# A change to a kernel

A Trainium2 kernel in Tile. Each change is traced through the code before it is run; then its result is given, and at the end why.

## The inputs

From the reference program:

~~~python
D_MODEL = 1024
BATCH = 1
SEQ = 512
DEPTH = 1
DEC_BATCH = 8
DEC_SEQ = 16
PAST_LEN = 256
CHUNK = 64
EPS = 1e-6
D_INNER = 2 * D_MODEL
SSD_HEAD_DIM = 64
SSD_HEADS = D_INNER // SSD_HEAD_DIM
SSD_GROUPS = 8
SSD_HPG = SSD_HEADS // SSD_GROUPS
SSD_STATE = 128
CONV_WIDTH = 4
CONV_DIM = D_INNER + 2 * SSD_GROUPS * SSD_STATE
SSD_NORM_GROUP = D_INNER // SSD_GROUPS
POOL_WINDOWS = (2, 4, 8, 16)
POOL_GROUPS = len(POOL_WINDOWS)
D_POOL = D_MODEL
POOL_GROUP_DIM = D_POOL // POOL_GROUPS
POOL_HIST = max(POOL_WINDOWS) - 1
D_FF = 4 * D_MODEL
N_BRANCH = 2
SPLIT_Z = D_INNER
SPLIT_XBC = SPLIT_Z + CONV_DIM
SPLIT_DT = SPLIT_XBC + SSD_HEADS
SPLIT_POOL = SPLIT_DT + D_POOL
D_IN_PROJ = SPLIT_POOL + N_BRANCH * D_MODEL
kernel_name = 'hybrid_ssd_pool_streaming_encoder_step'
~~~

The reference program's inputs, by name, type and shape:

~~~text
x_prompt: float32 [1, 512, 1024]
x_sample: float32 [8, 16, 1024]
state_ssm: float32 [1, 8, 32, 64, 128]
state_conv: float32 [1, 8, 3, 4096]
state_pool: float32 [1, 8, 15, 1024]
c_prompt: float32 [1, 1024]
c_sample: float32 [8, 1024]
w_ada: float32 [1, 1024, 6144]
b_ada: float32 [1, 6144]
g_pre_mix: float32 [1, 1024]
g_post_mix: float32 [1, 1024]
g_pre_mlp: float32 [1, 1024]
g_post_mlp: float32 [1, 1024]
w_in: float32 [1, 1024, 9248]
conv_w: float32 [1, 4, 4096]
conv_b: float32 [1, 4096]
dt_bias: float32 [1, 32]
a_log: float32 [1, 32]
d_skip: float32 [1, 32]
g_ssd_norm: float32 [1, 2048]
w_ssd_out: float32 [1, 2048, 1024]
w_pool_group: float32 [1, 4, 256, 256]
pool_scale: float32 [1, 1024]
w_o: float32 [1, 1024, 1024]
w_up: float32 [1, 1024, 4096]
w_down: float32 [1, 4096, 1024]
~~~

## The kernel

This version passes the check below. Parts that the changes do not touch are left out, as marked.

~~~python
from contextlib import ExitStack
import concourse.bass as bass
import concourse.tile as tile
from concourse import mybir
from concourse._compat import with_exitstack
F32 = mybir.dt.float32
F32R = mybir.dt.float32r
I32 = mybir.dt.int32
AF = mybir.ActivationFunctionType
ALU = mybir.AluOpType
PSUM = bass.MemoryType.PSUM
DRAM = bass.MemoryType.DRAM
D = 1024
DI = 2048
CD = 4096
NPROJ = 9248
DFF = 4096
EPS = 1e-6
NT = 5
TOK = 640
C_XBC = 2048
C_DT = 6144
C_POOL = 6176
C_GA = 7200
C_GB = 8224
CONST_PARTS = ("ident", "i4", "up", "us", "smp", "sms", "ones", "bm", "b4", "rc", "par")
def _const_layout():
    widths = dict(ident=128, i4=32, up=128, us=128, smp=128, sms=128, ones=128, bm=8, b4=4, rc=64, par=2)
    lay, o = {}, 0
    for n in CONST_PARTS:
        lay[n] = (o, o + widths[n])
        o += widths[n]
    return lay, o
CL, CW = _const_layout()
def _const_array():
# ... lines 36 to 40 left out
    parts = dict(
        ident=s == l, i4=(s % 32) == np.arange(32)[None, :], up=s <= l, us=(s <= l) & same, smp=s > l, sms=(s > l) & same,
        ones=np.ones((128, 128)), bm=(s // 16) == np.arange(8)[None, :],
        b4=((s // 16) % 4) == np.arange(4)[None, :], rc=np.broadcast_to(rc, (128, 64)),
        par=((s // 16) % 2) == np.arange(2)[None, :],
    )
# ... lines 47 to 54 left out
):
    nc = tc.nc
    V, S, T, G, Y = nc.vector, nc.scalar, nc.tensor, nc.gpsimd, nc.sync
    xin = [x_prompt[0, 128 * t:128 * (t + 1), :] for t in range(4)] + [x_sample.rearrange("b s d -> (b s) d")]
    yout = [y_prompt[0, 128 * t:128 * (t + 1), :] for t in range(4)] + [y_sample.rearrange("b s d -> (b s) d")]
    pp = ctx.enter_context(tc.tile_pool(name="persist", bufs=1))
    wp = ctx.enter_context(tc.tile_pool(name="weights", bufs=1))
    dp = ctx.enter_context(tc.tile_pool(name="scratch", bufs=1, space=DRAM))
    psb = ctx.enter_context(tc.tile_pool(name="psb", bufs=2, space=PSUM))
    pss = ctx.enter_context(tc.tile_pool(name="pss", bufs=4, space=PSUM))
    ident = pp.tile([128, 128], F32, name="ident")
    ada = pp.tile([128, 48, 9], F32, name="ada")
    cT = pp.tile([128, 8, 32], F32, name="cT")
    S1 = pp.tile([128, 8, 9], F32, name="S1")
    S2 = pp.tile([128, 8, 9], F32, name="S2")
    colf = pp.tile([128, 120], F32, name="colf")
    BADA, GPM, GPL, CB, GSN, PSC = 0, 48, 56, 64, 96, 112
    acs_d = dp.tile([5, 32, 128], F32, name="acs_d")
    dec_d = dp.tile([16, 2, 8], F32, name="dec_d")
    ms_d = dp.tile([8, 640], F32, name="ms_d")
    rs_d = dp.tile([8, 640], F32, name="rs_d")
    yg_d = dp.tile([16, 128, 640], F32, name="yg_d")
    ta_d = dp.tile([8, 128, 640], F32, name="ta_d")
    yp_d = dp.tile([8, 128, 640], F32, name="yp_d")
    bf_d = dp.tile([8, 128, 640], F32, name="bf_d")
    g_d = dp.tile([2, 9, 1024], F32, name="g_d")
    def bank(name):
        return pss.tile([128, 512], F32, tag="s", name=name)
    def big(name):
        return psb.tile([128, 1024], F32, tag="big", name=name)
    def raw(src, name, shape=None):
        r = wp.tile([128, 2048], F32, tag="raw", name=name, bufs=2)
        v = r if shape is None else r.rearrange(shape[0], **shape[1])
        if isinstance(src, (list, tuple)):
            for d, s in src:
                Y.dma_start(v[d], s)
        else:
            Y.dma_start(v, src)
        return v
    ring = {"n": 0, "extra": None}
    spare = {"slots": []}
    def split(src, shape, kw, first=True):
# ... lines 97 to 99 left out
        elif ring["extra"] is not None and ring["n"] % 5 == 3:
            h = ring["extra"].tile([128, 1024], F32R, tag="wxh", name="wxh", bufs=1).rearrange(shape, **kw)
            l = ring["extra"].tile([128, 1024], F32R, tag="wxl", name="wxl", bufs=1).rearrange(shape, **kw)
        else:
            h = wp.tile([128, 1024], F32R, tag="wh", name="wh", bufs=4).rearrange(shape, **kw)
            l = wp.tile([128, 1024], F32R, tag="wl", name="wl", bufs=4).rearrange(shape, **kw)
# ... lines 106 to 109 left out
    KF = ("p (k f) -> p k f", dict(k=8))
    def raw_cols(w, c0, name, n=256, k0=0):
        if n == 256:
            return raw(w[128 * k0:128 * k0 + 1024, c0:c0 + 256].rearrange("(k p) f -> p k f", p=128), name, KF)
        r = wp.tile([128, 2048], F32, tag="raw", name=name, bufs=2)
        v = r[:, :8 * n].rearrange("p (k f) -> p k f", k=8)
        Y.dma_start(v, w[128 * k0:128 * k0 + 1024, c0:c0 + n].rearrange("(k p) f -> p k f", p=128))
        return v
    def split_k(r3, i, first=True):
        return split(r3[:, :, 128 * i:128 * (i + 1)], *KF, first=first)
    PS0 = 256
    def reg(ps, g):
        return ps[:, 256:512] if g == 0 else ps[:, 512:896]
    def fmm(ps, w, act, ks, first, last, groups=(0, 1)):
        wh, wl = w
        (ah, al) = act
        n = len(ks)
        for i, (kw, ka) in enumerate(ks):
            for j, (ww, aa) in enumerate(((wh, ah), (wh, al), (wl, ah))):
                for g in groups:
                    T.matmul(reg(ps, g), ww[:, kw, :], aa[g][:, ka, :],
                             start=first and i == 0 and j == 0, stop=last and i == n - 1 and j == 2)
    def fmm_parts(parts, w, act, g):
        for k in range(8):
            for j, (ww, aa) in enumerate(((w[0], act[0]), (w[0], act[1]), (w[1], act[0]))):
                T.matmul(parts[g], ww[:, k, :], aa[g][:, k, :], start=k == 0 and j == 0, stop=k == 7 and j == 2)
    K8 = [(k, k) for k in range(8)]
    def tmp(tag, name):
        return pp.tile([128, 640], F32, tag=tag, name=name, bufs=2)
    def act_tiles(name):
        h = [pp.tile([128, 8, 256], F32R, tag="ah0", name=name + "h0"), pp.tile([128, 8, 384], F32R, tag="ah1", name=name + "h1")]
        l = [pp.tile([128, 8, 256], F32R, tag="al0", name=name + "l0"), pp.tile([128, 8, 384], F32R, tag="al1", name=name + "l1")]
        return h, l
    def tok_cols(a, t):
        return a[0][:, :, 128 * t:128 * (t + 1)] if t < 2 else a[1][:, :, 128 * (t - 2):128 * (t - 1)]
    def put(pair, k, src, tmp=None):
        h, l = pair
        for g, sl in ((0, slice(0, 256)), (1, slice(256, 640))):
            S.copy(h[g][:, k, :], src[:, sl])
            V.tensor_tensor(l[g][:, k, :], src[:, sl], h[g][:, k, :].bitcast(F32), ALU.subtract)
    def rsqrt(pool, m, shape, dst, tag):
        full = [40, 128] if tag[:2] == "nr" else shape
        y = pool.tile(full, F32, tag=tag[:2] + "y", name=tag + "y", bufs=1)[0:shape[0]]
        a = pool.tile(full, F32, tag=tag[:2] + "a", name=tag + "a", bufs=1)[0:shape[0]]
        V.tensor_scalar(y.bitcast(I32), m.bitcast(I32), 1, None, ALU.logical_shift_right)
        V.tensor_scalar(y.bitcast(I32), y.bitcast(I32), -1, 0x5F3759DF, ALU.mult, ALU.add)
        for it in range(3):
            V.tensor_tensor(a, y, y, ALU.mult)
            V.scalar_tensor_tensor(a, a, -0.5, m, ALU.mult, ALU.mult)
            V.scalar_tensor_tensor(dst if it == 2 else y, a, 1.5, y, ALU.add, ALU.mult)
    def rsqrt_col(pool, ssq, dst, tag, t):
        w = pool.tile([128, 8], F32, tag=tag, name=f"{tag}{t}", bufs=2)
# ... lines 162 to 175 left out
    cp = es_c.enter_context(tc.tile_pool(name="cssd", bufs=1))
    cst = cp.tile([128, CW], F32, name="cst")
    def K(n):
        return cst[:, CL[n][0]:CL[n][1]]
    colw = cp.tile([128, 128], F32, name="colw")
    dsk = cp.tile([128, 16], F32, name="dsk")
    scT = cp.tile([128, 32, 24], F32, name="scT")
    dts = cp.tile([128, NT, 32], F32, name="dts")
    dA = cp.tile([128, NT, 32], F32, name="dA")
    nacs = cp.tile([128, NT, 32], F32, name="nacs")
    dte = cp.tile([128, NT, 32], F32, name="dte")
    dcb = cp.tile([128, 4, 32], F32, name="dcb")
    dS = cp.tile([128, 16, 8], F32, name="dS")
    eo = cp.tile([128, 2, 32], F32, name="eo")
    bc32 = cp.tile([128, 3, 32], F32, name="bc32")
    es_p = ExitStack()
    pr = es_p.enter_context(tc.tile_pool(name="prologue", bufs=1))
    c9 = pr.tile([72, 128], F32, name="c9")
# ... lines 194 to 196 left out
    rowf = pr.tile([120, 128], F32, name="rowf")
    for o, a, n in ((BADA, b_ada, 48), (GPM, g_pre_mix, 8), (GPL, g_pre_mlp, 8), (CB, conv_b, 32), (GSN, g_ssd_norm, 16), (PSC, pool_scale, 8)):
        Y.dma_start(rowf[o:o + n, :], a.rearrange("o (n p) -> (o n) p", p=128))
    wdt = pr.tile([128, 8, 32], F32, name="wdt")
    Y.dma_start(wdt, w_in[0, :, C_DT:C_DT + 32].rearrange("(k p) f -> p k f", p=128))
    xt = []
    for t in range(NT):
        xx = pr.tile([128, 1024], F32, name=f"x{t}")
# ... lines 205 to 207 left out
    for b in range(4):
        ww = []
        for i in range(2):
            w = pr.tile([128, 8, 256], F32, tag="wada", name=f"wada0_{b}{i}", bufs=4) if b != 3 else None
            ww.append((w, w_ada[0, :, 1024 * i + 256 * b:1024 * i + 256 * (b + 1)].rearrange("(k p) f -> p k f", p=128)))
        ada_w.append(ww)
    roww = pr.tile([128, 128], F32, name="roww")
    for i, a in enumerate((dt_bias, a_log, d_skip)):
        G.dma_start(bc32[:, i, :], a[0].partition_broadcast(128))
    spr = pr.tile([120, 1024], F32, name="spr")
    G.dma_start(spr, state_pool.rearrange("o b k c -> (o b k) c"))
    ct = pr.tile([72, 128], F32, name="ct")
    S.activation(ct, c9, AF.Tanh, scale=0.5)
    V.scalar_tensor_tensor(ct, ct, 1.0, c9, ALU.add, ALU.mult)
    V.tensor_scalar(ct, ct, 0.5, None, ALU.mult)
# ... lines 223 to 233 left out
    def ada_steps(name, c0, n, pool, tag, gidx=None, gcols=0, g0=0):
        st = {}
        kr = 2048 // (4 * n)
        def step(k):
            if k == 0:
                st["ps"] = bank(f"ada{name}")
            if k % kr == 0:
                st["w"] = raw(w_ada[0, 128 * k:128 * (k + kr), c0:c0 + 4 * n].rearrange("(k p) f -> p k f", p=128), f"wada{name}_{k}",
                              ("p (k f) -> p k f", dict(k=kr)))
            if k == 0 and gidx is not None:
                st["bb"], st["bh"] = tmp("tA", f"bg{name}"), tmp("tB", f"bh{name}")
                for i in range(gcols // n):
# ... lines 246 to 248 left out
            for cg in range(4):
                T.matmul(st["ps"][32 * cg:32 * cg + 32, 0:n], cT[:, k, :], st["w"][:, k % kr, n * cg:n * (cg + 1)],
                         start=k == 0, stop=k == 7, tile_position=(0, 32 * cg))
        def fin():
            rows = st["rows"] = pool.tile([128, 640], F32, tag=tag, name=f"adarow{name}", bufs=2)[:, 0:n]
            S.copy(rows, st["ps"][:, 0:n])
            if gidx is not None:
                for i in range(gcols // n):
                    pr_ = slice(32 * (g0 + i), 32 * (g0 + i) + 9)
                    V.tensor_tensor(rows[pr_, :], rows[pr_, :], st["bb"][pr_, 0:n], ALU.add)
                    V.tensor_tensor(rows[pr_, :], rows[pr_, :], st["bh"][pr_, 0:n], ALU.mult)
                    G.dma_start(g_d[gidx, :, n * i:n * (i + 1)], rows[pr_, :])
        def fin2():
            rows = st["rows"]
            nj = n // 128
            pt = bank(f"adaT{name}")
            for j in range(nj):
                T.transpose(pt[:, 128 * j:128 * (j + 1)], rows[:, 128 * j:128 * (j + 1)], ident)
            sl = slice(c0 // 128, c0 // 128 + 4 * nj)
            V.tensor_tensor(
                ada[:, sl, :].rearrange("p (c j) r -> p c j r", j=nj),
                pt[:, 0:n].rearrange("p (j c r) -> p c j r", j=nj, r=32)[:, :, :, 0:9],
                colf[:, sl].rearrange("p (c j) -> p c j", j=nj).unsqueeze(3).broadcast_to([128, 4, nj, 9]), ALU.add)
        import functools
        return [functools.partial(step, k) for k in range(8)] + [fin, fin2]
    ssq = pr.tile([128, NT], F32, name="ssq")
    rst = pr.tile([128, NT], F32, name="rst")
    for t in range(NT):
        junk = pr.tile([128, 1024], mybir.dt.bfloat16, tag="junk", name=f"junk{t}", bufs=1)
        S.activation(junk, xt[t], AF.Square, accum_out=ssq[:, t:t + 1])
    V.tensor_scalar(ssq, ssq, 1.0 / D, EPS, ALU.mult, ALU.add)
    rsqrt(pr, ssq, [128, NT], rst, "n0")
    for t in range(NT):
        V.tensor_scalar(xt[t], xt[t], rst[:, t:t + 1], None, ALU.mult)
    POOL_ORDER = (0, 1, 2, 3)
    uh, ul = act_tiles("u")
    u = (uh, ul)
    spT = []
    for q in range(2):
        ps = bank(f"spT{q}")
        for i in range(4):
            c = 4 * q + i
            T.transpose(ps[:, 120 * i:120 * (i + 1)], spr[:, 128 * c:128 * (c + 1)], ident[0:120, 0:120])
        sp_ = tmp("tB", f"spT{q}")[:, 0:480]
        S.copy(sp_, ps[:, 0:480])
        spT.append(sp_.rearrange("p (i r) -> p i r", r=120))
    adap = {}
    def ada_load(b):
        for i, (w, src) in enumerate(ada_w[b]):
            if w is None:
                ada_w[b][i] = (raw(src, f"wada0_3{i}", KF), src)
            else:
                Y.dma_start(w, src)
    def ada_mm(b):
        ps = adap[b] = bank(f"ada0{b}")
        for k in range(8):
            for cg in range(4):
                T.matmul(ps[32 * cg:32 * cg + 32, 0:128], cT[:, k, :], ada_w[b][cg // 2][0][:, k, 128 * (cg % 2):128 * (cg % 2) + 128],
                         start=k == 0, stop=k == 7, tile_position=(0, 32 * cg))
        rows = adap[b, "r"] = pr.tile([128, 128], F32, tag="rows", name=f"rows{b}", bufs=2)
        S.copy(rows, ps[:, 0:128])
    def ada_cols(b):
        ps, rows = adap.pop(b), adap.pop((b, "r"))
        T.transpose(ps[:, 128:256], rows, ident)
        for i in range(2):
            sl = slice(8 * i + 2 * b, 8 * i + 2 * b + 2)
            V.tensor_tensor(ada[:, sl, :], ps[:, 128 + 64 * i:192 + 64 * i].rearrange("p (c r) -> p c r", r=32)[:, :, 0:9],
                            colf[:, sl].unsqueeze(2).broadcast_to([128, 2, 9]), ALU.add)
        kb = slice(2 * b, 2 * b + 2)
        V.scalar_tensor_tensor(S1[:, kb, :], ada[:, 8 + 2 * b:10 + 2 * b, :], 1.0,
                               colf[:, GPM + 2 * b:GPM + 2 * b + 2].unsqueeze(2).broadcast_to([128, 2, 9]), ALU.add, ALU.mult)
        uu = pr.tile([128, 2, 640], F32, tag="uu", name=f"uu{b}", bufs=1)
        for i in range(2):
            k = 2 * b + i
            V.tensor_scalar(uu[:, i, 0:512], xT[:, k, 0:512], S1[:, k, 0:1], ada[:, k, 0:1], ALU.mult, ALU.add)
        u4 = uu[:, :, 512:640].rearrange("p k (b s) -> p k b s", b=8)
        V.tensor_tensor(u4, xT[:, kb, 512:640].rearrange("p k (b s) -> p k b s", b=8),
                        S1[:, kb, 1:9].unsqueeze(3).broadcast_to([128, 2, 8, 16]), ALU.mult)
        V.tensor_tensor(u4, u4, ada[:, kb, 1:9].unsqueeze(3).broadcast_to([128, 2, 8, 16]), ALU.add)
        for g, sl in ((0, slice(0, 256)), (1, slice(256, 640))):
            S.copy(uh[g][:, kb, :], uu[:, :, sl])
            V.tensor_tensor(ul[g][:, kb, :], uu[:, :, sl], uh[g][:, kb, :].bitcast(F32), ALU.subtract)
    def dt_part(b, k):
        for j, aa in enumerate((uh, ul)):
            for t in range(4):
                T.matmul(dps[32 * t:32 * t + 32, 0:128], wdt[:, k, :], tok_cols(aa, t)[:, k, :].bitcast(F32),
                         start=k == 0 and j == 0, stop=k == 7 and j == 1, tile_position=(0, 32 * t))
            T.matmul(dps4[32 * b:32 * b + 32, 0:128], wdt[:, k, :], tok_cols(aa, 4)[:, k, :].bitcast(F32),
                     start=k == 2 * b and j == 0, stop=k == 2 * b + 1 and j == 1, tile_position=(0, 32 * b))
    ada_load(0)
    ada_load(1)
    r3 = raw_cols(w_in[0], C_POOL + 256 * POOL_ORDER[0], "wp_first")
    ada_mm(0)
    xT = pr.tile([128, 8, 640], F32, name="xT")
    for k in range(8):
# ... lines 344 to 359 left out
    S.copy(xT[:, 4:8, 512:640], ps.rearrange("p (k n) -> p k n", k=4))
    dps, dps4 = bank("dtp"), bank("dtp4")
    pps, pw = {}, {}
    for i in range(2):
# ... lines 364 to 383 left out
    dtT = tmp("tA", "dtT")
    S.copy(dtT[:, 0:128], dps[:, 0:128])
    S.copy(dtT[:, 128:256], dps4[:, 0:128])
    ps = bank("dtt")
    T.transpose(ps[:, 0:128], dtT[:, 0:128], ident)
    T.matmul(ps[:, 128:160], dtT[:, 128:256], K("i4"), start=True, stop=True)
    dx = cp.tile([128, NT, 32], F32, name="dx")
    V.tensor_tensor(dx, ps[:, 0:160].rearrange("p (t h) -> p t h", t=NT),
                    bc32[:, 0, :].unsqueeze(1).broadcast_to([128, NT, 32]), ALU.add)
    V.tensor_copy(dsk[0:64, :], bc32[0:64, 2, 0::2])
    V.tensor_copy(dsk[64:128, :], bc32[64:128, 2, 1::2])
    Y.dma_start(cst[:, 160:CW], consts[:, 160:CW])
    es_p.close()
    es_p = ExitStack()
    pr = es_p.enter_context(tc.tile_pool(name="pooling", bufs=1))
    e = pr.tile([128, NT, 32], F32, name="spe")
    S.activation(e, dx, AF.Abs)
    S.activation(e, e, AF.Exp, scale=-1.0)
    q = pr.tile([128, NT, 32], F32, name="spq")
    s2 = pr.tile([128, NT, 32], F32, name="sps")
# ... lines 404 to 413 left out
    ea = pr.tile([128, 32], F32, name="ea")
    S.activation(ea, bc32[:, 1, :], AF.Exp)
    V.scalar_tensor_tensor(dA, dts, -1.0, ea.unsqueeze(1).broadcast_to([128, NT, 32]), ALU.mult, ALU.mult)
    dAp, dAs = dA[:, 0:4, :], dA[:, 4, :]
    def csum(name, mp, ms):
        ps = bank(name)
        T.matmul(ps[:, 0:128], K(mp), dAp, start=True, stop=True)
        T.matmul(ps[:, 128:160], K(ms), dAs, start=True, stop=True)
        return ps[:, 0:160].rearrange("p (t h) -> p t h", t=NT)
    def dt_sums():
        acs_ps = csum("acs", "up", "us")
        S.activation(nacs, acs_ps, AF.Copy, scale=-1.0)
        es = pr.tile([128, 32], F32, name="es")
        S.activation(es, acs_ps[:, 4, :], AF.Exp)
        V.tensor_tensor(eo, es.unsqueeze(1).broadcast_to([128, 2, 32]), K("par").unsqueeze(2).broadcast_to([128, 2, 32]), ALU.mult)
        S.activation(dte, csum("dte", "smp", "sms"), AF.Exp)
        ps = bank("tot")
        T.matmul(ps[:, 0:128], K("ones"), dAp, start=True, stop=True)
        S.activation(dcb, ps[:, 0:128].rearrange("p (t h) -> p t h", t=4), AF.Exp)
        acsT = pr.tile([32, 640], F32, name="acsT")
        psa, psc = bank("acsTa"), bank("acsTb")
        for t in range(4):
            T.matmul(psa[0:32, 128 * t:128 * (t + 1)], dA[:, t, :], K("up"), start=True, stop=True)
        T.matmul(psc[0:32, 0:128], dAs, K("us"), start=True, stop=True)
        T.matmul(psc[0:32, 128:136], dAs, K("bm"), start=True, stop=True)
        S.copy(acsT[:, 0:512], psa[0:32, :])
        S.copy(acsT[:, 512:640], psc[0:32, 0:128])
        decr = pr.tile([32, 8], F32, name="decr")
        S.activation(decr, psc[0:32, 128:136], AF.Exp)
        G.dma_start(acs_d.rearrange("t h l -> h t l"), acsT.rearrange("h (t l) -> h t l", t=NT))
        G.dma_start(dec_d.rearrange("q j b -> (q j) b"), decr)
        for j in range(2):
            G.dma_start(dS[64 * j:64 * (j + 1)], dec_d[:, j, :].partition_broadcast(64))
    wpl = pr.tile([128, 2048], F32, name="wpl")
    wplv = wpl.rearrange("p (g k f) -> p g k f", g=4, k=2)
    Y.dma_start(wplv, w_pool_group[0].rearrange("g (k p) f -> p g k f", p=128))
    npo = pr.tile([120, 1024], F32, name="npo")
    npp = pr.tile([15, 1024], F32, name="npp")
    pms = {}
    def p_post(ft):
        gi, i = divmod(ft, 2)
        w = (2, 4, 8, 16)[gi]
        if i == 0:
            pms[gi] = tuple([pr.tile([128, 2, n], F32R, tag=f"pm{c}{z}", name=f"pm{c}{z}_{gi}", bufs=2) for z, n in enumerate((256, 384))] for c in "hl")
        ps = pps.pop(ft)
        pv = ps[:, PS0:PS0 + 640].rearrange("p (b s) -> p b s", s=16)
        pb = pr.tile([128, 40, 31], F32, tag="pb", name=f"pb{ft}", bufs=2)
# ... lines 461 to 465 left out
        while step < w:
            lo2 = 15 - (w - 2 * step)
            nx = pr.tile([128, 40, 31], F32, tag="ps", name=f"psum{ft}_{step}", bufs=2)
            V.tensor_tensor(nx[:, :, lo2:31], cur[:, :, lo2:31], cur[:, :, lo2 - step:31 - step], ALU.add)
            cur, step = nx, 2 * step
        pm = pr.tile([128, 640], F32, tag="pm", name=f"pm{ft}", bufs=2)
# ... lines 472 to 478 left out
    def np_out():
        ft, pb = pending.pop(0)
        pt = bank(f"npT{ft}")
        T.transpose(pt[0:15, 0:128], pb[:, 31, 16:31], ident)
        pbc = pr.tile([128, 120], F32, tag="pbc", name=f"pbc{ft}", bufs=2)
        V.tensor_copy(pbc.rearrange("p (b s) -> p b s", b=8), pb[:, 32:40, 16:31])
        T.transpose(pt[0:120, 128:256], pbc, ident)
        S.copy(npp[:, 128 * ft:128 * (ft + 1)], pt[0:15, 0:128])
        S.copy(npo[:, 128 * ft:128 * (ft + 1)], pt[0:120, 128:256])
    def p_pair(gi):
        r3 = raw_cols(w_in[0], C_POOL + 256 * gi, f"wp{gi}")
        for i in range(2):
            pps[2 * gi + i] = big(f"pp{2 * gi + i}")
            fmm(pps[2 * gi + i], split_k(r3, i, gi != POOL_ORDER[1]), u, K8, True, True)
            np_out()
            p_post(2 * gi + i)
    def ypool(gi):
        h = wp.tile([128, 1024], F32R, tag="wh", name="wh", bufs=4)[:, 0:512].rearrange("p (k f) -> p k f", k=2)
        l = wp.tile([128, 1024], F32R, tag="wl", name="wl", bufs=4)[:, 0:512].rearrange("p (k f) -> p k f", k=2)
        S.copy(h, wplv[:, gi])
        V.tensor_tensor(l, wplv[:, gi], h.bitcast(F32), ALU.subtract)
        for i in range(2):
            ft = 2 * gi + i
            ps = big(f"ypp{ft}")
            fmm(ps, (h[:, :, 128 * i:128 * (i + 1)], l[:, :, 128 * i:128 * (i + 1)]), pms[gi], [(0, 0), (1, 1)], True, True)
            yp = pr.tile([128, 640], F32, tag="yp", name=f"yp{ft}", bufs=2)
            S.activation(yp, ps[:, PS0:PS0 + 640], AF.Identity, scale=colf[:, PSC + ft:PSC + ft + 1])
            G.dma_start(yp_d[ft], yp)
    gst = {}
    def gate(which, f):
# ... lines 509 to 512 left out
        th = tmp("tA", f"tg{which}{f}")
        S.activation(th, ps[:, PS0:PS0 + 640], AF.Tanh, scale=0.5)
        if which == "a":
            G.dma_start(ta_d[f], th)
        else:
# ... lines 518 to 520 left out
            G.dma_start(bf_d[f], yp)
    gate_list = [lambda w=w, f=f: gate(w, f) for w in "ab" for f in range(8)]
    for i in range(2):
        p_post(2 * POOL_ORDER[0] + i)
# ... lines 525 to 528 left out
    for q in range(4):
        scr = pr.tile([24, 1024], F32, tag="scr", name=f"scr{q}", bufs=2)
# ... lines 531 to 546 left out
    A = es_a.enter_context(tc.tile_pool(name="phaseA", bufs=1))
    xcs, szs = {}, {}
    def conv_tile(ps, dst, ci, rc, slot):
        pv = ps[:, PS0:PS0 + 640].rearrange("p (b s) -> p b s", s=16)
        rw = A.tile([128, 40, 19], F32, tag="rw", name=f"rw{ci}", bufs=2)
# ... lines 552 to 555 left out
        ac = A.tile([128, 640], F32, tag="ac", name=f"ac{ci}", bufs=2)
        a3 = ac.rearrange("p (b s) -> p b s", s=16)
        S.activation(ac, ps[:, PS0:PS0 + 640], AF.Identity, bias=colf[:, CB + ci:CB + ci + 1], scale=colw[:, 96 + ci:97 + ci])
        for k in range(3):
            V.scalar_tensor_tensor(a3, rw[:, :, k:k + 16], colw[:, 32 * k + ci:32 * k + ci + 1], a3, ALU.mult, ALU.add)
        th = A.tile([128, 640], F32, tag="th", name=f"th{ci}", bufs=2)
# ... lines 562 to 564 left out
    def proj(g):
        st = {}
        cols = (2 * g, 2 * g + 1, 16 + g, 24 + g)
        def xtile(i):
            if i == 0:
                st["xc"] = xcs[g] = A.tile([128, 4, 640], F32, tag="xc", name=f"xc{g}", bufs=2)
                st["rc"] = A.tile([128, 4, 27], F32, tag="rc", name=f"rcc{g}", bufs=2)
                st["r"] = raw_cols(w_in[0], C_XBC + 256 * g, f"wxs{g}")
            if i == 2:
                st["r"] = raw([((slice(None), slice(None), slice(128 * j, 128 * (j + 1))),
                                w_in[0, :, C_XBC + 2048 + 1024 * j + 128 * g:C_XBC + 2048 + 1024 * j + 128 * (g + 1)].rearrange("(k p) f -> p k f", p=128))
                               for j in range(2)], f"wbc{g}", KF)
            ps = big(f"px{g}_{i}")
            fmm(ps, split_k(st["r"], i % 2), u, K8, True, True)
            conv_tile(ps, st["xc"][:, i, :], cols[i], st["rc"], i)
        def conv_out():
            pt = bank(f"ncT{g}")
            T.transpose(pt[0:108, 0:128], st["rc"].rearrange("p a b -> p (a b)"), ident)
            nct = A.tile([108, 128], F32, tag="nct", name=f"nct{g}", bufs=1)
            S.copy(nct, pt[0:108, 0:128])
            for i, c in enumerate(cols):
                G.dma_start(conv_prompt[0, 0, :, 128 * c:128 * (c + 1)], nct[27 * i:27 * i + 3, :])
                G.dma_start(conv_sample[0].rearrange("b k c -> (b k) c")[:, 128 * c:128 * (c + 1)], nct[27 * i + 3:27 * (i + 1), :])
        def ztile(i):
            if i == 0:
                st["sz"] = szs[g] = A.tile([128, 2, 640], F32, tag="sz", name=f"sz{g}", bufs=2)
                st["r"] = raw_cols(w_in[0], 256 * g, f"wz{g}")
            ps = big(f"pz{g}_{i}")
            fmm(ps, split_k(st["r"], i), u, K8, True, True)
            th = A.tile([128, 640], F32, tag="th", name=f"tz{g}_{i}", bufs=2)
            S.activation(th, ps[:, PS0:PS0 + 640], AF.Tanh, scale=0.5)
            V.scalar_tensor_tensor(st["sz"][:, i, :], th, 1.0, ps[:, PS0:PS0 + 640], ALU.add, ALU.mult)
            if i == 1:
                conv_out()
        return [lambda i=i: xtile(i) for i in range(4)] + [lambda i=i: ztile(i) for i in range(2)]
    later = []
    def ssd(g):
        st = {}
        hs = slice(4 * g, 4 * g + 4)
        def common(t):
            xc = st["xc"]
            n = f"{g}_{t}"
            ts = slice(128 * t, 128 * (t + 1))
            ab = A.tile([128, 4, 128], F32, tag="ab", name="ab" + n, bufs=3)
            Y.dma_start(ab, acs_d[t, hs, :].partition_broadcast(128))
            tp = bank("tp" + n)
            for i in range(3):
                T.transpose(tp[:, 128 * i:128 * (i + 1)], xc[:, i, ts], ident)
            T.matmul(tp[:, 384:512], xc[:, 2, ts], xc[:, 3, ts], start=True, stop=True)
            xr = A.tile([128, 4, 64], F32, tag="xr", name="xr" + n, bufs=2)
            xrd = A.tile([128, 4, 64], F32, tag="xrd", name="xrd" + n, bufs=2)
            bt = A.tile([128, 128], F32, tag="bt", name="bt" + n, bufs=2)
            V.tensor_tensor(xr, tp[:, 0:256].rearrange("p (h d) -> p h d", h=4),
                            dts[:, t, hs].unsqueeze(2).broadcast_to([128, 4, 64]), ALU.mult)
            S.copy(bt, tp[:, 256:384])
            cb = A.tile([128, 128], F32, tag="cb", name="cb" + n, bufs=2)
            V.tensor_tensor(cb, tp[:, 384:512], K("us" if t == 4 else "up"), ALU.mult)
            V.tensor_tensor(xrd, xr, dte[:, t, hs].unsqueeze(2).broadcast_to([128, 4, 64]), ALU.mult)
            M = A.tile([128, 4, 128], F32, tag="M", name="M" + n, bufs=2)
            for hh in range(4):
                V.tensor_scalar(M[:, hh, :], ab[:, hh, :], nacs[:, t, 4 * g + hh:4 * g + hh + 1], 0.0, ALU.add, ALU.min)
            S.activation(M, M, AF.Exp)
            V.tensor_tensor(M, M, cb.unsqueeze(1).broadcast_to([128, 4, 128]), ALU.mult)
            if 0 < t < 4:
                S.activation(ab, ab, AF.Exp)
                V.tensor_tensor(ab, ab, xc[:, 3, ts].unsqueeze(1).broadcast_to([128, 4, 128]), ALU.mult)
            return xc, n, ts, ab, xr, xrd, bt, M
        def skip(qq, ts, py):
            V.scalar_tensor_tensor(st["yb"][:, qq, ts], st["xc"][:, qq, ts], dsk[:, 2 * g + qq:2 * g + qq + 1],
                                   py[:, 128 * qq:128 * (qq + 1)], ALU.mult, ALU.add)
        def diag(py, qq, xr, M, stop):
            for j in range(2):
                T.matmul(py[64 * j:64 * (j + 1), 128 * qq:128 * (qq + 1)], xr[:, 2 * qq + j, :], M[:, 2 * qq + j, :],
                         start=True, stop=stop)
        def prep(t):
            st[t] = common(t)
        def prompt(t):
            xc, n, ts, ab, xr, xrd, bt, M = st.pop(t)
            hprev = st.get("h")
            py = bank("py" + n)
            for qq in range(2):
                diag(py, qq, xr, M, t == 0)
                if t:
                    for j in range(2):
                        hx = 2 * qq + j
                        T.matmul(py[64 * j:64 * (j + 1), 128 * qq:128 * (qq + 1)], hprev[:, 64 * hx:64 * (hx + 1)], ab[:, hx, :],
                                 start=False, stop=True)
            for qq in range(2):
                skip(qq, ts, py)
            sp = bank("sp" + n)
            T.matmul(sp[:, 0:256], bt, xrd, start=True, stop=True)
            hn = A.tile([128, 256], F32, tag="hn", name="hn" + n, bufs=2)
            if t == 0:
                S.copy(hn, sp[:, 0:256])
            else:
                V.tensor_tensor(hn.rearrange("p (h d) -> p h d", h=4), hprev.rearrange("p (h d) -> p h d", h=4),
                                dcb[:, t, hs].unsqueeze(2).broadcast_to([128, 4, 64]), ALU.mult)
                V.tensor_tensor(hn, hn, sp[:, 0:256], ALU.add)
            st["h"] = hn
            if t == 3:
# ... lines 665 to 667 left out
                hf = A.tile([128, 2, 128], F32, tag="hf", name="hf" + n, bufs=1)
                S.copy(hf, pt[:, 0:256].rearrange("p (q n) -> p q n", q=2))
                G.dma_start(ssm_prompt[0, 0, hs, :, :].rearrange("(q h) p n -> (h p) q n", q=2), hf)
        def start():
            st["xc"], st["sz"] = xcs.pop(g), szs.pop(g)
            st["yb"] = A.tile([128, 2, 640], F32, tag="yb", name=f"yb{g}", bufs=1)
            st["h0"] = []
            for qq in range(2):
                h0 = A.tile([128, 8, 128], F32, tag="h0", name=f"h0{g}_{qq}", bufs=2)
                Y.dma_start(h0, state_ssm[0, :, 4 * g + 2 * qq:4 * g + 2 * qq + 2, :, :].rearrange("b h p n -> (h p) b n"))
                st["h0"].append(h0)
        def sample_t():
            st["yo"] = po = bank(f"yo{g}")
            for qq in range(2):
                hT = A.tile([128, 8, 128], F32, tag="hT", name=f"hT{g}_{qq}", bufs=1)
# ... lines 683 to 687 left out
                for par in range(2):
                    for c in range(4):
                        o = 256 * par + 128 * qq
                        T.matmul(po[32 * c:32 * c + 32, o:o + 128], st["xc"][:, 3, 512 + 32 * c:512 + 32 * c + 32],
                                 hT[:, 2 * c + par, :], start=True, stop=True, tile_position=(0, 32 * c))
            st["yos"] = yo = A.tile([128, 640], F32, tag="th", name=f"yos{g}", bufs=2)[:, 0:512]
            V.tensor_tensor(yo.rearrange("p (e h d) -> p e h d", e=2, h=4), po.rearrange("p (e h d) -> p e h d", e=2, h=4),
                            eo[:, :, hs].unsqueeze(3).broadcast_to([128, 2, 4, 64]), ALU.mult)
            V.tensor_tensor(yo[:, 0:256], yo[:, 0:256], yo[:, 256:512], ALU.add)
        def sample_a():
            xc, n, ts, ab, xr, xrd, bt, M = st["s"] = st.pop(4)
            yo = st["yos"]
            py = bank("py" + n)
            for qq in range(2):
                diag(py, qq, xr, M, True)
                T.matmul(py[:, 128 * qq:128 * (qq + 1)], yo[:, 128 * qq:128 * (qq + 1)], ident, start=False, stop=True, skip_group_check=True)
                skip(qq, ts, py)
        def sample_b():
            xc, n, ts, ab, xr, xrd, bt, M = st["s"]
            hl = A.tile([128, 8, 128], F32, tag="hT", name=f"hl{n}", bufs=1).rearrange("p b n -> p (b n)").bitcast(F32R)
            xh, xl, bh, bl = hl[:, 0:256], hl[:, 256:512], hl[:, 512:640], hl[:, 640:768]
            x2 = xrd.rearrange("p h d -> p (h d)")
            S.copy(bh, bt)
            S.copy(xh, x2)
            V.tensor_tensor(bl, bt, bh.bitcast(F32), ALU.subtract)
            V.tensor_tensor(xl, x2, xh.bitcast(F32), ALU.subtract)
            bm = A.tile([128, 2, 4, 128], F32R, tag="bm", name="bm" + n, bufs=1)
            for c, z in enumerate((bh, bl)):
                for b in range(4):
                    S.activation(bm[:, c, b, :], z.bitcast(F32), AF.Copy, scale=K("b4")[:, b:b + 1])
            for qq in range(2):
                h0 = st["h0"][qq]
                sps = [bank(f"ss{n}_{qq}{hb}") for hb in range(2)]
                for hb, sp in enumerate(sps):
                    rows = slice(64 * hb, 64 * (hb + 1))
                    for j, (xx, c) in enumerate(((xh, 0), (xh, 1), (xl, 0))):
                        T.matmul(sp, xx[rows, 128 * qq:128 * (qq + 1)], bm[rows, c, :, :], start=j == 0, stop=j == 2, tile_position=(64 * hb, 0))
                for hb, sp in enumerate(sps):
                    for b in range(4):
                        V.scalar_tensor_tensor(h0[:, 4 * hb + b, :], h0[:, 4 * hb + b, :], dS[:, 2 * g + qq, 4 * hb + b:4 * hb + b + 1],
                                               sp[:, 128 * b:128 * (b + 1)], ALU.mult, ALU.add)
                G.dma_start(ssm_sample[0, :, 4 * g + 2 * qq:4 * g + 2 * qq + 2, :, :].rearrange("b h p n -> (h p) b n"), h0)
        def finish():
            yb, sz = st["yb"], st["sz"]
            for i in range(2):
                V.tensor_tensor(sz[:, i, :], yb[:, i, :], sz[:, i, :], ALU.mult)
            G.dma_start(yg_d[2 * g:2 * g + 2].rearrange("i p n -> p i n"), sz)
            q0 = A.tile([128, 640], F32, tag="th", name=f"sq{g}", bufs=2)
            q1 = A.tile([128, 640], F32, tag="th", name=f"sr{g}", bufs=2)
            S.activation(q0, sz[:, 0, :], AF.Square)
            S.activation(q1, sz[:, 1, :], AF.Square)
            V.tensor_tensor(q0, q0, q1, ALU.add)
            later.append((g, q0))
        def finish2():
            g, q0 = later.pop(0)
            pm_ = bank(f"ms{g}")
            for c in range(4):
                T.matmul(pm_[32 * c:32 * c + 32, 0:160], K("ones")[:, 0:32], q0[:, 160 * c:160 * (c + 1)], start=True, stop=True,
                         tile_position=(0, 32 * c))
            msr = A.tile([128, 160], F32, tag="msr", name=f"msr{g}", bufs=1)
            S.copy(msr, pm_[:, 0:160])
            Y.dma_start(ms_d[g].rearrange("(c n) -> c n", c=4), msr[0:128:32, :])
        def seq(*fs):
            return lambda: [f() for f in fs]
        P = lambda t: (lambda: prompt(t))
        R = lambda t: (lambda: prep(t))
        return [seq(start, R(0)), seq(P(0), R(1)), seq(P(1), R(2)), seq(P(2), R(3)), seq(P(3), R(4), sample_t),
                sample_a, sample_b, finish, finish2]
    def rstd(i, g0, g1):
        n = 5 * (g1 - g0)
        msr = cp.tile([40, 128], F32, tag="msall", name=f"msall{i}", bufs=1)[0:n, :]
        rsr = cp.tile([40, 128], F32, tag="rsall", name=f"rsall{i}", bufs=1)[0:n, :]
        Y.dma_start(msr, ms_d[g0:g1].rearrange("g (t l) -> (g t) l", t=NT))
        V.tensor_scalar(msr, msr, 1.0 / 1024, EPS, ALU.mult, ALU.add)
        rsqrt(cp, msr, [n, 128], rsr, f"nr{i}")
        Y.dma_start(rs_d[g0:g1].rearrange("g (t l) -> (g t) l", t=NT), rsr)
    def merge(main, side):
        n, m = len(main), len(side)
        j = 0
        for i, f in enumerate(main):
            f()
            while j < m and (j + 1) * n <= (i + 1) * m:
                side[j]()
                j += 1
        while j < m:
            side[j]()
            j += 1
# ... lines 775 to 778 left out
    AD = {2: a1[:5], 3: a1[5:], 4: a2[:5], 5: a2[5:]}
    for g in range(1, 8):
# ... lines 781 to 784 left out
        merge(main, side)
    V.scalar_tensor_tensor(S2, ada[:, 32:40, :], 1.0, colf[:, GPL:GPL + 8].unsqueeze(2).broadcast_to([128, 8, 9]), ALU.add, ALU.mult)
    rstd(0, 0, 7)
    merge(gate_list[:6], ssd(7))
# ... lines 789 to 794 left out
    B = es_b.enter_context(tc.tile_pool(name="phaseB", bufs=1))
    ynh, ynl = [], []
    for g in range(8):
        rb = B.tile([128, 640], F32, tag="rb", name=f"rb{g}", bufs=3)
        Y.dma_start(rb, rs_d[g].partition_broadcast(128))
        hh = [B.tile([128, 2, 256], F32R, name=f"ynh0_{g}"), B.tile([128, 2, 384], F32R, name=f"ynh1_{g}")]
        ll = [B.tile([128, 2, 256], F32R, name=f"ynl0_{g}"), B.tile([128, 2, 384], F32R, name=f"ynl1_{g}")]
        for i in range(2):
            yg = B.tile([128, 640], F32, tag="yg", name=f"yg{g}_{i}", bufs=4)
            Y.dma_start(yg, yg_d[2 * g + i])
            V.scalar_tensor_tensor(yg, yg, colf[:, GSN + 2 * g + i:GSN + 2 * g + i + 1], rb, ALU.mult, ALU.mult)
            put((hh, ll), i, yg)
        ynh.append(hh)
        ynl.append(ll)
    mh, ml = act_tiles("m")
# ... lines 810 to 828 left out
    E = ctx.enter_context(tc.tile_pool(name="phaseC", bufs=1))
    def load_g(i, name):
        gp = E.tile([128, 1024], F32, tag="gp", name=name + "p", bufs=1)
        gs = E.tile([128, 1024], F32, tag="gs", name=name + "s", bufs=1)
        Y.dma_start(gp, g_d[i, 0].partition_broadcast(128))
        for b in range(8):
            Y.dma_start(gs[16 * b:16 * (b + 1), :], g_d[i, 1 + b].partition_broadcast(16))
        return gp, gs
    def tmm(ps, act, t, ws, ka, cols, first, last):
        ah, al = tok_cols(act[0], t), tok_cols(act[1], t)
        n = len(ws)
        for i, (wh, wl) in enumerate(ws):
            k = ka + i
            for j, (aa, ww) in enumerate(((ah, wh), (ah, wl), (al, wh))):
                T.matmul(ps, aa[:, k, :], ww[:, cols], start=first and i == 0 and j == 0, stop=last and i == n - 1 and j == 2)
    def rms(ssq, t, tag):
        r = E.tile([128, 1], F32, tag=tag + "r", name=f"{tag}r{t}", bufs=2)
        rsqrt_col(E, ssq, r, tag, t)
        return r
    x1 = [E.tile([128, 1024], F32, name=f"x1_{t}") for t in range(NT)]
    sq = E.tile([128, NT, 4], F32, name="sqs")
    HELD = {}
    es_o = ExitStack()
    O = es_o.enter_context(tc.tile_pool(name="wo", bufs=1))
    ws = []
    for kk in range(4):
        r = raw(w_o[0, 256 * kk:256 * (kk + 1), :].rearrange("(k p) f -> p k f", p=128), f"wo{kk}", ("p (k f) -> p k f", dict(k=2)))
        for i in range(2):
            if len(ws) < 2:
                ws.append(split(r[:, i, :], "p f -> p f", {}))
            else:
                h = O.tile([128, 1024], F32R, name=f"woh{kk}{i}")
                l = O.tile([128, 1024], F32R, name=f"wol{kk}{i}")
# ... lines 862 to 866 left out
    T_ORDER = (4, 2, 3, 0, 1)
# ... lines 868 to 871 left out
    HC = [slice(0, 512), slice(512, 1024)]
    def wo_tile(t):
        ps = big(f"po{t}")
        ah, al = tok_cols(mh, t), tok_cols(ml, t)
        a = O.tile([128, 1024], F32, tag="xh", name=f"ag{t}", bufs=3)
        def mm(half, k):
            for j, (aa, ww) in enumerate(((ah, ws[k][0]), (ah, ws[k][1]), (al, ws[k][0]))):
                T.matmul(ps[:, HC[half]], aa[:, k, :], ww[:, HC[half]], start=k == 0 and j == 0, stop=k == 7 and j == 2)
        order = [(h, k) for k in range(8) for h in range(2)] if t == 4 else [(h, k) for h in range(2) for k in range(8)]
        for h, k in order:
            mm(h, k)
        for half, hc in enumerate(HC):
            jk = O.tile([128, 512], mybir.dt.bfloat16, tag="jk", name=f"jk{t}{half}", bufs=2)
# ... lines 885 to 887 left out
        for half, hc in enumerate(HC):
            V.scalar_tensor_tensor(x1[t][:, hc], a[:, hc], r1, x1[t][:, hc], ALU.mult, ALU.add)
            jk = O.tile([128, 512], mybir.dt.bfloat16, tag="jk", name=f"jl{t}{half}", bufs=2)
            S.activation(jk, x1[t][:, hc], AF.Square, accum_out=sq[:, t, 2 + half:3 + half])
        r2 = rms(sq[:, t, 2:4], t, "rb")
        V.tensor_scalar(a[:, HC[0]], x1[t][:, HC[0]], r2, None, ALU.mult)
        S.activation(a[:, HC[1]], x1[t][:, HC[1]], AF.Copy, scale=r2)
        return a
    def make_v(t, a):
        vht, vlt = tok_cols(vh, t), tok_cols(vl, t)
        for kq in range(2):
            ks = slice(4 * kq, 4 * kq + 4)
# ... lines 900 to 902 left out
            vv = O.tile([128, 512], F32, tag="vv", name=f"vv{t}{kq}", bufs=2)
            v3 = vv.rearrange("p (k n) -> p k n", k=4)
            if t < 4:
                for k in range(4):
                    kk = 4 * kq + k
                    sl = slice(128 * k, 128 * (k + 1))
                    if kq:
                        S.activation(vv[:, sl], pt[:, sl], AF.Identity, bias=ada[:, 24 + kk, 0:1], scale=S2[:, kk, 0:1])
                    else:
                        V.tensor_scalar(vv[:, sl], pt[:, sl], S2[:, kk, 0:1], ada[:, 24 + kk, 0:1], ALU.mult, ALU.add)
            else:
                v4 = vv.rearrange("p (k b s) -> p k b s", k=4, b=8)
                V.tensor_tensor(v4, pt.rearrange("p (k b s) -> p k b s", k=4, b=8), S2[:, ks, 1:9].unsqueeze(3).broadcast_to([128, 4, 8, 16]), ALU.mult)
                V.tensor_tensor(v4, v4, ada[:, 24 + 4 * kq:28 + 4 * kq, 1:9].unsqueeze(3).broadcast_to([128, 4, 8, 16]), ALU.add)
            S.copy(vht[:, ks, :], v3)
            V.tensor_tensor(vlt[:, ks, :], v3, vht[:, ks, :].bitcast(F32), ALU.subtract)
# ... lines 919 to 926 left out
    def up_first(i, r):
        w = split_k(r, i % 2, i < 3)
        if i < 2:
            ps = big(f"pu0{i}")
            parts = [reg(ps, 0), reg(ps, 1)]
        else:
            if i == 2:
                shared.append(bank("pu0g0"))
            parts = [shared[0][:, 256 * (i - 2):256 * (i - 1)], bank(f"pu0{i}g1")[:, 0:384]]
        first.append((parts, w))
        fmm_parts(parts, w, (vh, vl), 1)
# ... lines 938 to 948 left out
    F = ctx.enter_context(tc.tile_pool(name="mlp", bufs=1))
    g2 = load_g(1, "g2")
    acc = [F.tile([128, 1024], F32, name=f"acc{t}") for t in range(NT)]
    hid = {}
    def up(e):
        hh = [F.tile([128, 4, 256], F32R, tag="hh0", name=f"hh0_{e}", bufs=2), F.tile([128, 4, 384], F32R, tag="hh1", name=f"hh1_{e}", bufs=2)]
        ll = [F.tile([128, 4, 256], F32R, tag="hl0", name=f"hl0_{e}", bufs=2), F.tile([128, 4, 384], F32R, tag="hl1", name=f"hl1_{e}", bufs=2)]
        for fp in range(2):
            for i in range(2):
                k = 2 * fp + i
                if e and i == 0:
                    r3 = raw_cols(w_up[0], 512 * e + 256 * fp, f"wu{e}{fp}")
                rl = F.tile([128, 640], F32, tag="rl", name=f"rl{e}{k}", bufs=2)
# ... lines 962 to 969 left out
                V.tensor_tensor(rl, rl, rl, ALU.mult)
                put((hh, ll), k, rl)
        hid[e] = (hh, ll)
    def w_rows(e, slots):
        ws = []
        for kk in range(2):
            r = raw(w_down[0, 512 * e + 256 * kk:512 * e + 256 * (kk + 1), :].rearrange("(k p) f -> p k f", p=128), f"wd{e}{kk}",
                    ("p (k f) -> p k f", dict(k=2)))
            for i in range(2):
                if slots:
                    spare["slots"] = [slots.pop(0)]
                ws.append(split(r[:, i, :], "p f -> p f", {}))
        return ws
    def down(es):
        acts = [hid.pop(e) for e in es]
        if len(es) == 2:
            tags = [t for g, n in ((0, 2), (1, 3)) for t in [(f"ah{g}", f"al{g}", n)]]
            slots = []
            for th_, tl_, n in tags:
                m = 2048 * n // 2
                bh = pp.tile([128, 8, 256 if n == 2 else 384], F32R, tag=th_, name="wv" + th_).rearrange("p a b -> p (a b)")
                bl = pp.tile([128, 8, 256 if n == 2 else 384], F32R, tag=tl_, name="wv" + tl_).rearrange("p a b -> p (a b)")
                slots += [(bh[:, 1024 * i:1024 * (i + 1)], bl[:, 1024 * i:1024 * (i + 1)]) for i in range(n)]
        else:
            slots = []
        ws = [w_rows(e, slots if i else []) for i, e in enumerate(es)]
        last = es[-1] == 7
        for t in range(NT):
            cuts = (0, 512, 768, 1024) if last and t == NT - 1 else (0, 512, 1024)
            parts = [slice(a, b) for a, b in zip(cuts, cuts[1:])]
            ag = []
            for i, hc in enumerate(parts):
# ... lines 1002 to 1008 left out
                if last:
                    jk = F.tile([128, 512], mybir.dt.bfloat16, tag="jk", name=f"jf{i}{t}", bufs=2)
                    S.activation(jk[:, 0:hc.stop - hc.start], acc[t][:, hc], AF.Square, accum_out=sq[:, t, i:i + 1])
                    if i < 2:
                        ag.append(tmp("tAtB"[2 * i:2 * i + 2], f"agf{t}{i}"))
                    if len(parts) == 3 and i == 1:
                        V.tensor_tensor(sq[:, t, 1:2], sq[:, t, 0:1], sq[:, t, 1:2], ALU.add)
                    o = 512 if i else 0
# ... lines 1017 to 1028 left out
_INS = ['x_prompt', 'x_sample', 'state_ssm', 'state_conv', 'state_pool', 'c_prompt', 'c_sample',
        'w_ada', 'b_ada', 'g_pre_mix', 'g_post_mix', 'g_pre_mlp', 'g_post_mlp', 'w_in', 'conv_w', 'conv_b',
        'dt_bias', 'a_log', 'd_skip', 'g_ssd_norm', 'w_ssd_out', 'w_pool_group', 'pool_scale', 'w_o', 'w_up', 'w_down']
_OUTS = [(1, 512, 1024), (8, 16, 1024), (1, 1, 32, 64, 128), (1, 1, 3, 4096), (1, 1, 15, 1024),
         (1, 8, 32, 64, 128), (1, 8, 3, 4096), (1, 8, 15, 1024)]
def kernel(**inputs):
# ... lines 1035 to 1042 left out
    for name, a in given:
        arrays[f"in_{name}_dram"] = a
        args.append(nc.dram_tensor(f"in_{name}_dram", a.shape, _mybir.dt.from_np(a.dtype), kind="ExternalInput").ap())
    for i, shape in enumerate(_OUTS):
        args.append(nc.dram_tensor(f"out_{i}_dram", shape, F32, kind="ExternalOutput").ap())
# ... lines 1048 to 1052 left out
~~~

## The check

Each version is built for the chip and then run in the instruction-level simulator with its race detector on. The run must end, and the outputs must be finite and agree with the reference within bounds. A version can fail by a data race, a semaphore race, a deadlock, NaN or inf, wrong values, a read of memory that it has not written, or a refusal by the build. The simulator fills memory that was never written with NaN and refuses most reads of bytes that still belong to an earlier tile. Tile gives a tile its slot at its first write; tiles of one tag take their slots in the order in which the code first writes them, while other ready work may be reordered; a deadlock over slots is found when the kernel is built.

## Change 1, to the kernel above

~~~diff
--- before.py
+++ after.py
@@ -183,6 +183,7 @@
     dts = cp.tile([128, NT, 32], F32, name="dts")
     dA = cp.tile([128, NT, 32], F32, name="dA")
     nacs = cp.tile([128, NT, 32], F32, name="nacs")
+    pacs = cp.tile([128, NT, 32], F32, name="pacs")
     dte = cp.tile([128, NT, 32], F32, name="dte")
     dcb = cp.tile([128, 4, 32], F32, name="dcb")
     dS = cp.tile([128, 16, 8], F32, name="dS")
@@ -292,7 +293,7 @@
         sp_ = tmp("tB", f"spT{q}")[:, 0:480]
         S.copy(sp_, ps[:, 0:480])
         spT.append(sp_.rearrange("p (i r) -> p i r", r=120))
-    adap = {}
+    adap, uus = {}, {}
     def ada_load(b):
         for i, (w, src) in enumerate(ada_w[b]):
             if w is None:
@@ -317,7 +318,7 @@
         kb = slice(2 * b, 2 * b + 2)
         V.scalar_tensor_tensor(S1[:, kb, :], ada[:, 8 + 2 * b:10 + 2 * b, :], 1.0,
                                colf[:, GPM + 2 * b:GPM + 2 * b + 2].unsqueeze(2).broadcast_to([128, 2, 9]), ALU.add, ALU.mult)
-        uu = pr.tile([128, 2, 640], F32, tag="uu", name=f"uu{b}", bufs=1)
+        uu = uus[b] = pr.tile([128, 2, 640], F32, tag="uu", name=f"uu{b}", bufs=1)
         for i in range(2):
             k = 2 * b + i
             V.tensor_scalar(uu[:, i, 0:512], xT[:, k, 0:512], S1[:, k, 0:1], ada[:, k, 0:1], ALU.mult, ALU.add)
@@ -329,12 +330,12 @@
             S.copy(uh[g][:, kb, :], uu[:, :, sl])
             V.tensor_tensor(ul[g][:, kb, :], uu[:, :, sl], uh[g][:, kb, :].bitcast(F32), ALU.subtract)
     def dt_part(b, k):
-        for j, aa in enumerate((uh, ul)):
-            for t in range(4):
-                T.matmul(dps[32 * t:32 * t + 32, 0:128], wdt[:, k, :], tok_cols(aa, t)[:, k, :].bitcast(F32),
-                         start=k == 0 and j == 0, stop=k == 7 and j == 1, tile_position=(0, 32 * t))
-            T.matmul(dps4[32 * b:32 * b + 32, 0:128], wdt[:, k, :], tok_cols(aa, 4)[:, k, :].bitcast(F32),
-                     start=k == 2 * b and j == 0, stop=k == 2 * b + 1 and j == 1, tile_position=(0, 32 * b))
+        uu = uus[b]
+        for t in range(4):
+            T.matmul(dps[32 * t:32 * t + 32, 0:128], wdt[:, k, :], uu[:, k - 2 * b, 128 * t:128 * (t + 1)],
+                     start=k == 0, stop=k == 7, tile_position=(0, 32 * t))
+        T.matmul(dps4[32 * b:32 * b + 32, 0:128], wdt[:, k, :], uu[:, k - 2 * b, 512:640],
+                 start=k == 2 * b, stop=k == 2 * b + 1, tile_position=(0, 32 * b))
     ada_load(0)
     ada_load(1)
     r3 = raw_cols(w_in[0], C_POOL + 256 * POOL_ORDER[0], "wp_first")
@@ -423,6 +424,7 @@
     def dt_sums():
         acs_ps = csum("acs", "up", "us")
         S.activation(nacs, acs_ps, AF.Copy, scale=-1.0)
+        S.copy(pacs, acs_ps)
         es = pr.tile([128, 32], F32, name="es")
         S.activation(es, acs_ps[:, 4, :], AF.Exp)
         V.tensor_tensor(eo, es.unsqueeze(1).broadcast_to([128, 2, 32]), K("par").unsqueeze(2).broadcast_to([128, 2, 32]), ALU.mult)
@@ -621,17 +623,17 @@
             V.tensor_tensor(cb, tp[:, 384:512], K("us" if t == 4 else "up"), ALU.mult)
             V.tensor_tensor(xrd, xr, dte[:, t, hs].unsqueeze(2).broadcast_to([128, 4, 64]), ALU.mult)
             M = A.tile([128, 4, 128], F32, tag="M", name="M" + n, bufs=2)
+            V.tensor_tensor(M, ab, pacs[:, t, hs].unsqueeze(2).broadcast_to([128, 4, 128]), ALU.min)
             for hh in range(4):
-                V.tensor_scalar(M[:, hh, :], ab[:, hh, :], nacs[:, t, 4 * g + hh:4 * g + hh + 1], 0.0, ALU.add, ALU.min)
-            S.activation(M, M, AF.Exp)
+                S.activation(M[:, hh, :], M[:, hh, :], AF.Exp, bias=nacs[:, t, 4 * g + hh:4 * g + hh + 1])
             V.tensor_tensor(M, M, cb.unsqueeze(1).broadcast_to([128, 4, 128]), ALU.mult)
             if 0 < t < 4:
                 S.activation(ab, ab, AF.Exp)
                 V.tensor_tensor(ab, ab, xc[:, 3, ts].unsqueeze(1).broadcast_to([128, 4, 128]), ALU.mult)
             return xc, n, ts, ab, xr, xrd, bt, M
-        def skip(qq, ts, py):
-            V.scalar_tensor_tensor(st["yb"][:, qq, ts], st["xc"][:, qq, ts], dsk[:, 2 * g + qq:2 * g + qq + 1],
-                                   py[:, 128 * qq:128 * (qq + 1)], ALU.mult, ALU.add)
+        def skip(ts, py):
+            yt = st["yb"][:, :, ts]
+            V.tensor_tensor(yt, yt, py[:, 0:256].rearrange("p (q n) -> p q n", q=2), ALU.add)
         def diag(py, qq, xr, M, stop):
             for j in range(2):
                 T.matmul(py[64 * j:64 * (j + 1), 128 * qq:128 * (qq + 1)], xr[:, 2 * qq + j, :], M[:, 2 * qq + j, :],
@@ -649,8 +651,7 @@
                         hx = 2 * qq + j
                         T.matmul(py[64 * j:64 * (j + 1), 128 * qq:128 * (qq + 1)], hprev[:, 64 * hx:64 * (hx + 1)], ab[:, hx, :],
                                  start=False, stop=True)
-            for qq in range(2):
-                skip(qq, ts, py)
+            skip(ts, py)
             sp = bank("sp" + n)
             T.matmul(sp[:, 0:256], bt, xrd, start=True, stop=True)
             hn = A.tile([128, 256], F32, tag="hn", name="hn" + n, bufs=2)
@@ -671,6 +672,8 @@
         def start():
             st["xc"], st["sz"] = xcs.pop(g), szs.pop(g)
             st["yb"] = A.tile([128, 2, 640], F32, tag="yb", name=f"yb{g}", bufs=1)
+            for qq in range(2):
+                S.activation(st["yb"][:, qq, :], st["xc"][:, qq, :], AF.Copy, scale=dsk[:, 2 * g + qq:2 * g + qq + 1])
             st["h0"] = []
             for qq in range(2):
                 h0 = A.tile([128, 8, 128], F32, tag="h0", name=f"h0{g}_{qq}", bufs=2)
@@ -701,7 +704,7 @@
             for qq in range(2):
                 diag(py, qq, xr, M, True)
                 T.matmul(py[:, 128 * qq:128 * (qq + 1)], yo[:, 128 * qq:128 * (qq + 1)], ident, start=False, stop=True, skip_group_check=True)
-                skip(qq, ts, py)
+            skip(ts, py)
         def sample_b():
             xc, n, ts, ab, xr, xrd, bt, M = st["s"]
             hl = A.tile([128, 8, 128], F32, tag="hT", name=f"hl{n}", bufs=1).rearrange("p b n -> p (b n)").bitcast(F32R)
~~~

### Trace

1. Hunks, in order.
 - `pacs`: new tile in `cp`, [128, 5, 32] F32, 640 bytes per partition.
 - `adap, uus`: a Python dict is added; `ada_cols` also stores `uu` as `uus[b]` (tag "uu", bufs=1, pool `pr`).
 - `dt_part`: the moving operand becomes `uu[:, k - 2 * b, ...]`, one matmul per token tile instead of two (`uh`, `ul`); PSUM `dps`, `dps4` as before.
 - `dt_sums`: `S.copy(pacs, acs_ps)`.
 - `common`: four V add/min operations become one V min against `pacs`, and one Exp becomes four with bias `nacs`.
 - `skip`: one V add over both `qq`, in place on `yb`, without `dsk`.
 - `prompt`, `sample_a`: one `skip` call after the `qq` loop.
 - `start`: two S writes fill `yb` with `xc` times `dsk`.

2. Space. `cp` grows by 640 bytes per partition. Other growth is none: `uu` keeps its tag and one slot. The total cannot be formed with tiles left out, and the growth is small.

3. `dt_part` values. `uu` is [128, 2, 640]. For b=0, k=0,1 the index `k - 2 * b` is 0,1; for b=3, k=6,7 it is 0,1. Token tile t reads 128t to 128t+128, and the sample tile reads 512:640. `uh` and `ul` were split from the same columns: group 0 holds 0:256, group 1 holds 256:640, and `tok_cols(aa, 4)` is 256:384 of group 1, which is 512:640. So h + l equals `uu` up to rounding of the residual, and the sum is preserved. `wdt` and `uu` are both F32, in SBUF.

4. `dt_part` groups. For `dps`, start is at k=0 and stop at k=7, one 32-partition quadrant per t. The Trainium skill's PSUM page states that `first_mm` clears the bank only over the quadrants written, so the four column groups stay apart. For `dps4`, quadrant b starts at k=2b and stops at 2b+1: two matmuls, no longer four. Dropping the j=1 matmul also moved `stop` onto the surviving one. The groups are well formed.

5. Can `uu` be replaced before the matmuls read it? The tag has one slot, so `uu1` takes the bytes of `uu0` at its first write, `V.tensor_scalar(uu[:, i, 0:512], ...)`. The matmuls are now accessors of `uu0`, so its release includes them and V waits for PE. The calls of `ada_cols(b+1)` and `dt_part` sit in lines 364 to 383, left out. If `dt_part(b, 2b)` and `dt_part(b, 2b+1)` come before `ada_cols(b+1)`, the wait points backward and no cycle is possible. If they come later, the matmuls still need only `uu{b}`, `wdt` and their bank, none of which depends on `uu{b+1}`; they can be placed as ready work unless an accumulation order on the same bank ties them to later data, and `dps` runs k ascending. The printed part shows no cycle, but the call order is not visible. Lifetime is bounded: `S.copy(dtT[:, 0:128], dps[:, 0:128])` comes before `es_p.close()`.

6. `pacs` producer. `acs_ps` is [128, 5, 32] in the bank from `csum("acs", ...)`, columns 0:160. `nacs` is read from it with scale -1, and `pacs` from the same bytes on S. `pacs` is complete over all five t. S reading PSUM and writing F32 SBUF is legal. The first use is in `common`, which comes after the hidden call of `dt_sums`; `nacs`, which `common` already read, is produced one line earlier in the same function, so whatever call fills it fills `pacs`.

7. Decay in `common`. Old: exp(min(ab - acs, 0)). New: min(ab, acs), then Exp with bias -acs, giving exp(min(ab, acs) - acs). Where ab is larger this is exp(0)=1; otherwise exp(ab - acs). These are equal, and the exponent is never positive, so no overflow arises. The page on ScalarE gives `func(scale * in + bias)` with a single-rounding multiply-add, so the subtraction keeps its precision.
 Shapes: `pacs[:, t, hs]` is [128, 4], broadcast to [128, 4, 128] along l, matching `ab`. For g=0, hh=3 the bias is column 3; for g=7 it is column 31. Both V inputs start at partition 0, in one quadrant, so the cross-quadrant hang does not arise.

8. In-place `ab`. For t = 1, 2, 3, `S.activation(ab, ab, AF.Exp)` overwrites `ab` after the V min read it. It is a write after read across engines on a tracked tile, so Tile orders it. The four Exp pieces together cover `M[:, 0:4, :]` before `V.tensor_tensor(M, M, cb...)`, which depends on all four. Closed.

9. `yb` seeding. `start` writes `yb[:, 0, :]` and `yb[:, 1, :]`, all 640 columns, from `xc[:, 0]` and `xc[:, 1]`, with `dsk` columns 2g and 2g+1: the pairs `skip` used before. `AF.Copy` with a [128, 1] scale is a pointer operand, which the ScalarE page allows. `dsk` is filled on both halves before `es_p.close()`. `xc` comes from `xcs.pop(g)`; tile i is passed to `conv_tile` whole in `xtile(i)`, whose last lines are left out, and `R(0)` in the same `seq` already transposes `xc[:, 0:3]`.

10. Does the earlier first write of `yb` clash with its one slot? Its first write moves from `prompt(0)` to `start`. The previous owner's last read is `V.tensor_tensor(sz[:, i, :], yb[:, i, :], ...)` in `finish` of g-1. The list ends `..., finish, finish2]`, and `merge` drains its side list, so `finish` of g-1 is written before `start` of g unless lines 781 to 784 interleave lists. S then waits on V work that needs nothing from group g's `start`. No cycle.

11. `skip` arithmetic. yt is [128, 2, 128]; `py[:, 0:256]` as (q n) has q stride 128, matching the matmul columns. For t=0 columns 0:128 are added to once; for t=4, 512:640 once. Each column gets the seed plus one add, as before. There is one PSUM input only, which the PSUM page permits for V.

12. Does moving `skip` after both `qq` break accumulation in `sample_a`? Order on PE: diag qq=0 (start, partitions 0:64 then 64:128), the `yo` matmul with start=False onto columns 0:128, then diag qq=1 with start=True in the same bank. That clears bits over the whole bank, not data. Columns 0:128 have no later matmul, so their sums stand. The second `yo` matmul then hits columns 128:256, whose bits diag qq=1 set on all four quadrants, so it adds. In `prompt`, the `hprev` matmuls of qq=0 likewise precede diag of qq=1. The single V read depends on every write to `py`, and it removes the earlier V read between PE writes of one bank.

13. Weighing. No operand, value or coverage fault follows from the printed lines. The riskiest new access is PE reading `uu` through its single slot; its call order is hidden, but the matmuls need only `uu{b}`, and the copies of `dps` precede `es_p.close()`. Residual risk is slot order there and 640 bytes of space. The forecast is that the version passes.

Verdict before the run: it passes the check (chance of passing: 86 in 100).

### Result

The version passed the check. It also gave the right result on a Trainium2 chip.

## Why change 1 passed

A near version produced NaN or inf:

~~~text
NonfiniteError: dt.float32@ab0_0_2023_set+128:[[512, 128], [1, 128]]_acted has 277 nonfinite elements, 1.690673828125%
~~~

From that version to this one:

~~~diff
--- before.py
+++ after.py
@@ -184,4 +184,5 @@
     dA = cp.tile([128, NT, 32], F32, name="dA")
     nacs = cp.tile([128, NT, 32], F32, name="nacs")
+    pacs = cp.tile([128, NT, 32], F32, name="pacs")
     dte = cp.tile([128, NT, 32], F32, name="dte")
     dcb = cp.tile([128, 4, 32], F32, name="dcb")
@@ -424,4 +425,5 @@
         acs_ps = csum("acs", "up", "us")
         S.activation(nacs, acs_ps, AF.Copy, scale=-1.0)
+        S.copy(pacs, acs_ps)
         es = pr.tile([128, 32], F32, name="es")
         S.activation(es, acs_ps[:, 4, :], AF.Exp)
@@ -622,7 +624,8 @@
             V.tensor_tensor(xrd, xr, dte[:, t, hs].unsqueeze(2).broadcast_to([128, 4, 64]), ALU.mult)
             M = A.tile([128, 4, 128], F32, tag="M", name="M" + n, bufs=2)
+            V.tensor_tensor(M, ab, pacs[:, t, hs].unsqueeze(2).broadcast_to([128, 4, 128]), ALU.min)
             for hh in range(4):
-                S.activation(M[:, hh, :], ab[:, hh, :], AF.Exp, bias=nacs[:, t, 4 * g + hh:4 * g + hh + 1])
-            V.scalar_tensor_tensor(M, M, 1.0, cb.unsqueeze(1).broadcast_to([128, 4, 128]), ALU.min, ALU.mult)
+                S.activation(M[:, hh, :], M[:, hh, :], AF.Exp, bias=nacs[:, t, 4 * g + hh:4 * g + hh + 1])
+            V.tensor_tensor(M, M, cb.unsqueeze(1).broadcast_to([128, 4, 128]), ALU.mult)
             if 0 < t < 4:
                 S.activation(ab, ab, AF.Exp)
~~~

The version could most easily have broken at the exponent in `common`. `ab[:, hh, :]` carries the running sum over l on every partition s, and `nacs` is minus the sum at s. These sums fall, since `dA` is minus `dts` times an exponential, so for l before s the difference is positive and its Exp can overflow. `V.tensor_tensor(M, ab, pacs[:, t, hs]...ALU.min)` caps each element at the sum at s first. `pacs` and `nacs` come from the same `acs_ps`, so the exponent is at most 0 and Exp at most 1. The unwanted part is then zeroed by `cb`, whose mask is `up` or `us`.

The near version took Exp directly from `ab[:, hh, :]` and clamped with `ALU.min` against 1.0 only afterwards. Its message names `ab0_0` at offset +128, [[512, 128], [1, 128]]: group 0, tile 0, hh=1. It counts 277 of 128 × 128 = 16384 elements, 1.69 percent, nonfinite in the activation's result. The simulator stops there, before the later minimum could bring inf down to 1. The rule that decides is the message's: no nonfinite element in an activation's result. Whether that version would still end with right values on the chip is not run.

The trace in hindsight. The forecast was right. Step 7 decided it: it gave exp(min(ab, acs) - acs) and "the exponent is never positive, so no overflow arises", which is what the near version lacked. Step 13 ranked the `uu` slot as riskiest, while the near failure lies in the place that step 7 closed. Steps 5 and 10 rested partly on left-out call order, step 6 on a hidden call of `dt_sums`, and step 9 on left-out lines of `conv_tile`. The pass settles for this build the slot order of `uu` and `yb`, the writing of `pacs` and `xc` before use, and the 640 bytes of space.

To carry over. When a clamp before an Exp is rewritten, check that the bound is applied to the Exp's argument and not to its result: this checker stops at an inf that a later minimum and mask would remove.
